# A change to a kernel

A Trainium2 kernel in raw Bass. Each change is traced through the code before it is run; then its result is given, and at the end why.

## The inputs

From the reference program:

~~~python
D_MODEL = 2048
BATCH = 1
SEQ = 256
DEPTH = 1
GRID_W = 64
EPS = 1e-6
ROPE_THETA = 10000.0
DA_HEADS = 4
DA_HEAD_DIM = 128
DA_WIDTH = DA_HEADS * 2 * DA_HEAD_DIM
Q_BLOCK = 128
NA_HEADS = 8
NA_HEAD_DIM = 128
NA_WIDTH = NA_HEADS * NA_HEAD_DIM
NA_KH_MAX = 8
NA_KW = 16
D_FF = 4 * D_MODEL
N_BRANCHES = 2
IN_SPLITS = [DA_WIDTH, DA_WIDTH, DA_WIDTH, NA_WIDTH, NA_WIDTH, NA_WIDTH, N_BRANCHES * D_MODEL]
IN_COLS = sum(IN_SPLITS)
PE_DIM = 256
MIX_WIDTH = D_MODEL
ML_WIDTH = MIX_WIDTH // 2
ML_HEADS = 4
ML_DV = ML_WIDTH // ML_HEADS
ML_DQK = ML_DV // 2
ML_QK = ML_HEADS * ML_DQK
ML_CONV = 4
ML_CHUNK = 64
HG_WIDTH = MIX_WIDTH - ML_WIDTH
HG_EXPAND = 128
HG_HEADS = HG_WIDTH // HG_EXPAND
HG_DV = HG_WIDTH // HG_HEADS
HG_FDIM = HG_HEADS * HG_EXPAND
HG_CHUNK = 64
SPLIT_SIZES = (ML_QK, ML_QK, ML_WIDTH, ML_WIDTH, ML_WIDTH, ML_HEADS, ML_HEADS,
               HG_FDIM, HG_FDIM, HG_WIDTH, HG_WIDTH)
IN_COLS_2 = sum(SPLIT_SIZES)
_drawn_inputs = setup_inputs
def setup_inputs(seed=0):
    out = dict(first_inputs(seed))
    for name, value in second_inputs(seed + 1).items():
        if name != "x":
            out[name + "_2"] = value
    return out
def setup_inputs(seed=0):
    import zlib
    import numpy as np
    out = dict(_drawn_inputs(seed))
    spreads = {}
    factors = {'na_rpb': 3.279,
     'conv_b_2': 8.0,
     'ml_b_i_2': 64.0,
     'ml_norm_w_2': 8.0,
     'hg_lb_2': 3.043,
     'hg_norm_w_2': 5.051,
     'pe_norm_w_2': 40.51}
    for name, (base, spread) in spreads.items():
        noise = np.random.default_rng([zlib.crc32(name.encode()), seed]).standard_normal(out[name].shape)
        drawn = base * np.exp(spread * noise) if base else spread * noise
        out[name] = __import__('jax').numpy.asarray(drawn.astype(out[name].dtype))
    for name, factor in factors.items():
        out[name] = (out[name] * factor).astype(out[name].dtype)
    return out
~~~

## The kernel

This version passes the check below. Parts that the changes do not touch are left out, as marked.

~~~python
from contextlib import ExitStack
import numpy as np
import concourse.bass as bass
from concourse import mybir
F32 = mybir.dt.float32
F32R = mybir.dt.float32r
BF16 = mybir.dt.bfloat16
U8 = mybir.dt.uint8
ALU = mybir.AluOpType
ACT = mybir.ActivationFunctionType
AXX = mybir.AxisListType.X
P = 128
D = 2048
S = 256
EPS = 1e-6
BIG = 1e30
DSC = 128 ** -0.5
NRAW = 3
NSPL = 4
LEAD = 2
KB = 256
# ... lines 22 to 28 stand in the diff
N_DEEP = N_UP + 7
UP_FORMS = (N_UP + 4, N_UP + 5, N_UP + 6, N_UP + 9)
N_DN1 = N_DN + len(DN_ORDER[0])
N_IN2 = N_DN1 + len(DN_ORDER[1])
N_RES = N_IN2 + 68
N_PG = N_RES + 18
N_ALL = N_PG + 16
EARLY = {N_UP: (100, 101, 102), N_IN2: (N_IN2 - 9, N_IN2 - 7, N_IN2 - 3)}
C_MLP, C_N2, C_PE, C_CW, C_CB, C_LB, C_NW, C_IN = 0, 16, 32, 48, 80, 88, 104, 120
IN2_BLOCKS = (("hf", 0, 5128, 512), ("hf", 1, 5640, 512), ("qk", 0, 0, 512), ("qk", 1, 512, 512),
              ("nq", 0, 4096, 344), ("nq", 1, 4440, 344), ("nq", 2, 4784, 344),
              ("hv", 0, 6152, 512), ("hv", 1, 6664, 512), ("vm", 0, 1024, 512), ("vm", 1, 1536, 512),
              ("go", 0, 2048, 512), ("go", 1, 2560, 512), ("z", 0, 3072, 512), ("z", 1, 3584, 512),
              ("g", 0, 7176, 512), ("g", 1, 7688, 512))
LAST = "last"
class Count:
    def __init__(self, sem, step=1):
        self.sem, self.step, self.n, self.at = sem, step, 0, {}
    def on(self, *name):
        self.n += self.step
        self.at[name] = self.n
        return self.sem
    def value(self, name):
        return self.n if name == (LAST,) else self.at.get(name, 0)
class Queue:
    def __init__(self, e):
        self.e, self.past = e, {}
    def wait_ge(self, count, *name):
        v = count.value(name)
        if self.past.get(id(count), 0) < v:
            self.e.wait_ge(count.sem, v)
            self.past[id(count)] = v
# ... lines 61 to 63 left out
def program(nc, x, xt, w_in, w_a, w_b, w_out, w_up, w_down, w_in2, w_out2, w_pg, w_pe, p2,
            cols, lamv, rpb, rows, bif, cos_c, sin_c, nam_c, id_c, lvl_c, caus_c, out):
    with ExitStack() as ctx:
# ... lines 67 to 72 left out
        LO = [sb(f"lo{i}", [P, 2048], F32R) for i in range(NSPL)]
        XS = sb("xs", [P, 2, D])
# ... lines 75 to 97 left out
        s_prod = Count(sem("s_products"))
        s_pe = Count(sem("s_pe_side"))
        s_hi = Count(sem("s_weights_hi"))
        s_lo = Count(sem("s_weights_lo"))
        s_ach = Count(sem("s_act_high"))
        s_act = Count(sem("s_act_side"))
# ... lines 104 to 108 left out
        counts = [s_prod, s_pe, s_hi, s_lo, s_ach, s_act, s_dve, s_pool, s_out, s_out2, *s_raw]
# ... lines 110 to 115 left out
        def m(a, n):
            return M[:, int(a * KB):int(a * KB) + n]
# ... lines 118 to 123 left out
        COS, SIN = t2(64, 64), t2(64.5, 64)
        NAM = m(65, 64)
        TC, TS_ = m(66, 512), m(68, 512)
        R = [m(70, 512), m(72, 512)]
        LAMV = m(76, 512)
        PB = [m(74, 512).rearrange("p (c k) -> p c k", c=2), m(76, 512).rearrange("p (c k) -> p c k", c=2)]
        PT = [m(a, 256).rearrange("p (k q) -> p k q", k=2) for a in (50, 51, 52, 53)]
        PB_TURNED, OB_TURNED, SUB = [m(48, 256), m(49, 256)], [m(54, 256), m(55, 256)], m(56, 256)
        OB = SM[:, 0:256]
        JNK = SM[:, 512:768]
        BI = [m(66, 512), m(68, 512)]
        NP_ = [m(74, 256), m(75, 256)]
        NP_TURNED = [m(70, 256), m(71, 256)]
        NT = [m(76, 512).rearrange("p (k q) -> p k q", k=2), m(78, 512).rearrange("p (k q) -> p k q", k=2)]
        GT = [t2(a, 512) for a in (48, 52, 56, 60, 8, 12, 16, 20)]
        MX = t2(64, 2048)
        TMP = SM[:, 0:512]
        NB = m(0, 2048)
        Y = t2(48, 2048)
        Y2 = t2(64, 2048)
        as2 = lambda z: z.rearrange("p (a c) -> p a c", a=2)
        RIGHT, LENT = Y2[:, :, 1024:2048], as2(XS[:, 1, :])
        HALF = [as2(XS[:, t, :]) for t in range(2)]
        SUMS_OF = {(p, g): ((RIGHT, LENT), (LENT, RIGHT))[g] for p in range(2) for g in range(2)}
        SUMS_OF.update({(2 + s, 0): ((HALF[0] if s % 2 else as2(m(32, 2048))), HALF[1]) for s in range(len(UP_PAIRS))})
        UP_LAST = 1 + len(UP_PAIRS)
        FORM = cut4(SM[:, 0:512])
# ... lines 151 to 157 stand in the diff
        US = [t2(64, 512), t2(76, 512)]
        VM = M[:, 0:2056].rearrange("p (t h c) -> p t h c", t=2, h=4)
        HV, GO = (M[:, a:a + 2048].rearrange("p (t c) -> p t c", t=2) for a in (2056, 4104))
        MGB = m(56, 1024).rearrange("p (h s) -> p h s", h=4)
        QK, HQ, HK, HB, QKR, QKS = g8(32), g8(40), g8(48), g8(56), g8(64), g8(72)
        NQ = t2(16, 1032)
        HVT, REV = m(28, 1024), m(24.25, 128)
        NS = [t2(25, 512), t2(8, 512), t2(12, 512)]
        LG, IG, MG = SM[0:4, 0:256], SM[0:4, 256:512], SM[0:4, 512:768]
        XG, YG, OG = m(25, 256)[0:4, :], m(26, 256)[0:4, :], m(27, 256)[0:4, :]
        CC = ST[:, 64:80].rearrange("p (a t h) -> p a t h", a=2, t=2)
        EB = [m(70, 384), m(72, 384)]
        AB = [m(74, 384), m(75.5, 384)]
        LB, LM = ST[:, 16:24], ST[:, 24:32]
        HW_ = m(64, 1024).rearrange("p (h s) -> p h s", h=4)
        HP = m(68, 1024).rearrange("p (h s) -> p h s", h=4)
        HL, HR = (m(a, 512).rearrange("p (h s) -> p h s", h=4) for a in (68, 70))
        HKT = m(78, 512).rearrange("p (h s) -> p h s", h=4)
        A0 = m(72, 1024).rearrange("p (t h s) -> p t h s", t=2, h=4)
        A1 = m(76, 512).rearrange("p (h s) -> p h s", h=4)
        NF = m(40, 2048)
        PTT = m(34, 512).rearrange("p (k s) -> p k s", k=2)
        E = t2(0, 2048)
        SG = [m(56, 512), m(58, 512)]
        SUMS = [ST[:, 82 + 6 * t:88 + 6 * t] for t in range(2)]
        PIECES = ((0, 256), (256, 768), (768, 1536), (1536, 2048))
        R0 = [ST[:, 2 + t:3 + t] for t in range(2)]
        RS = [ST[:, 60 + t:61 + t] for t in range(2)]
        XT, PRE = m(32, 4096).rearrange("p (k s) -> p k s", k=16), M[:, 32 * KB - 16:32 * KB]
        XSQ = XS.rearrange("p t d -> p (t d)").rearrange("p (k s) -> p k s", k=16)
# ... lines 188 to 195 left out
        def weights(p, k, c):
            return down(2 * p + c, k) if p < 2 else slab(w_up, 512 * (D * (UP_PAIRS[p - 2] + 1 - c) + 4 * k * P), 512)
# ... lines 198 to 217 left out
        seven_at, up_seven = {}, {}
        for j in range(16):
            if j in up_seven:
                continue
            if j not in UP_PAIRS:
                plan("up", j, w_up, 512 * D * j, 16, 512, "r1")
                continue
            p, b0 = 2 + UP_PAIRS.index(j), len(blocks)
            for c in (1, 0):
                up_seven[j + 1 - c] = p, c
                blocks.append(("up", j + 1 - c, 512, []))
            for name in UP_ORDER:
                if name[0] == "S":
                    seven_at[p, 0, int(name[1])] = len(chunks)
                    if name == "S6":
# ... lines 233 to 235 left out
                k, c = int(name[0]), "ab".index(name[1])
# ... lines 237 to 242 left out
        for p in range(2):
            for name in DN_ORDER[p]:
                n = dn_at[p, name] = len(chunks)
                if name[0] in "AB":
                    seven_at[p, "AB".index(name[0]), int(name[1])] = n
                    chunks.append((None, 512, b0 + 2 * p, 0, 0, "seven", (p, "AB".index(name[0]), int(name[1]))))
                    continue
                k, c = int(name[:-1]), "ab".index(name[-1])
# ... lines 251 to 267 left out
        number = {(kind, j): b for b, (kind, j, n, ids) in enumerate(blocks)}
# ... lines 269 to 271 left out
        def freed(b):
            kind, j = blocks[b][:2]
            return s_dve if kind in on_dve or kind == "up" and j in up_seven else s_act
        ahead = {}
        for c in range(LEAD, N_ALL):
            ahead.setdefault(c - (LEAD + 1 if N_DEEP <= c < N_IN2 else LEAD), []).append(c)
        spare = {}
        for first, when in EARLY.items():
            for i, n in enumerate(when):
                ahead[first + i - LEAD].remove(first + i)
                ahead.setdefault(n, []).append(first + i)
        for i, (hi, lo) in enumerate(((8, 16), (24, 32), (40, 68))):
            spare[N_UP + i] = (SPARE[hi], SPARE[lo])
        for i, (hi, lo) in enumerate(((8, 16), (24, 32), (48, 56))):
            spare[N_IN2 + i] = (SPARE[hi], SPARE[lo])
        order = list(range(LEAD)) + [c for n in range(N_ALL) for c in ahead.get(n, ())]
# ... lines 288 to 290 left out
        for c in order:
            if not is_seven(c):
                ring.append(c)
            else:
                p, g, q = chunks[c][6]
                if q == 1:
                    ring.append(seven_at[p, g, 3])
                if q == 5:
                    ring.append(c)
        def free_at(i, c):
            return ring[i] - (N_DEEP <= ring[i] < N_IN2) if N_DEEP <= c < N_DN else i
        lent = [c for c in ring if N_DN <= c < N_IN2 - 8]
        slot_last, raw_slot, raw_past = {}, {}, {}
        for i, c in enumerate(ring):
            z = i if i < NRAW else min(range(NRAW + (c in lent)), key=lambda z: free_at(slot_last[z], c) if z in slot_last else -N_ALL)
            raw_slot[c], raw_past[c] = z, ring[slot_last[z]] if z in slot_last else None
            slot_last[z] = i
        passed, gate = {}, 0
        for c in order:
            mine = [raw_past[z] for z in ([c] if not is_seven(c) else [seven_at[(*chunks[c][6][:2], {1: 3, 5: 5}[chunks[c][6][2]])]] if chunks[c][6][2] in (1, 5) else [])]
            passed[c] = gate = max([gate] + [z - LEAD - (z >= N_DEEP) for z in mine if z is not None])
        def issue_behind(step):
            return min((c for c in order if c >= step and passed[c] > step), key=order.index)
        last_lent = [c for c in ring if raw_slot[c] == NRAW][-1]
        turns = [c for c in order if c not in spare]
        split_at = {c: i for i, c in enumerate(turns)}
        def raw_of(n):
            if is_seven(n) and n not in raw_slot:
                p, g, q = chunks[n][6]
                return SUMS_OF[p, g][int(q == 4)]
            z = RAW[raw_slot[n]] if raw_slot[n] < NRAW else XS[:, 0, :]
            return z[:, 0:4 * chunks[n][1]]
        def hi_of(n):
            z = spare[n][0] if n in spare else HI[split_at[n] % NSPL]
            return z[:, 0:4 * chunks[n][1]]
        def lo_of(n):
            z = spare[n][1] if n in spare else LO[split_at[n] % NSPL]
            return z[:, 0:4 * chunks[n][1]]
# ... lines 329 to 335 stand in the diff
                p, g, q = chunks[n][6]
                if half is not None:
                    slot, h, half = half, 1, None
                    operands.append(("form", p, g, q, slot, h, None, n))
                else:
                    slot = half = DN_SLOT.get(named[n], min(range(4), key=lambda z: last_use[z]))
                    operands.append(("form", p, g, q, slot, 0, last_use[slot], n))
                last_use[slot] = n
                operand_of[n] = len(operands) - 1
                later = [m for m in range(n + 1, N_IN2) if is_seven(m)]
                if half is not None and later:
                    last_use[half] = later[0]
            else:
                k, b = chunks[n][6], chunks[n][2]
                if n not in operand_of:
                    twin = [m for m in range(n + 1, min(n + 3, N_IN2)) if not is_seven(m) and chunks[m][6] == k]
                    slot = DN_SLOT.get(named[n], min(range(4), key=lambda z: last_use[z]))
                    operands.append(("k", k, None, None, slot, None, last_use[slot], n))
                    for z in [n] + twin[:1]:
                        operand_of[z] = len(operands) - 1
                        last_use[slot] = z
        assert [operands[operand_of[N_IN2 - 4 + g]][4] for g in range(4)] == [0, 1, 2, 3], last_use
        cuts_at, forms_at = {}, {}
        for i, o in enumerate(operands):
            cuts_at.setdefault(o[7] - 3, []).append(i)
            if o[0] == "form" and o[3] in (1, 2, 3, 4):
                forms_at.setdefault(max(o[7] - 5, N_DN1 + 1) if o[1] else o[7] - 5, []).append(i)
# ... lines 363 to 377 left out
        up_ends = [blocks[number["up", j]][3][-1] for j in up_seven]
# ... lines 379 to 381 left out
        up_evac = {seven_at[p, 0, 6] + (-1 if c else 1): number["up", j] for j, (p, c) in up_seven.items()}
        side = {}
        deep = [("ut", j) for j in range(16)]
        def beside(n, *step):
            side.setdefault(n, []).append(step)
        turns_of = {j: (6, 7, 12, 16, 28, 32, 36, 40)[i] for i, j in enumerate((0, 1, 2, 3, 6, 7, 8, 9))}
        turns_of.update({("hf", 0): N_IN2 + 4, ("hf", 1): N_IN2 + 8, ("qk", 0): N_IN2 + 12, ("qk", 1): N_IN2 + 16, ("hq", 0): N_IN2 + 24, ("hq", 1): N_IN2 + 28})
# ... lines 389 to 400 left out
        for j in range(2):
            beside(N_IN2 + 7 + 4 * j, "forget", j, 0)
            beside(N_IN2 + 9 + 4 * j, "forget", j, 1)
            beside(N_IN2 + 10 + 4 * j, "forget", j, 2)
            beside(N_IN2 + 11 + 4 * j, "forget", j, 3)
        for i in range(8):
            beside(N_IN2 + 16 + i, "conv", i)
        beside(N_IN2 + 25, "conv", 8)
        for j in range(2):
            beside(N_IN2 + 32 + 4 * j, "turn_v", j)
        beside(N_IN2 + 26, "hg", 0, 0)
        for i, n in enumerate((N_IN2 + 28, N_IN2 + 29, N_IN2 + 31)):
            beside(n, "gate", i)
        for i in range(1, 13):
            beside(N_IN2 + 30 + i, "hg", 0, i)
        for i in range(13):
            beside(N_IN2 + 43 + i, "hg", 1, i)
        beside(N_IN2 + 55, "ml_logs", 0)
        for h in range(6):
            beside(N_IN2 + 56 + h, "ml", h)
        for g in range(2):
            beside(N_IN2 + 62, "ya", g)
        beside(N_IN2 + 76, "p_parts")
        turns_of.update({("mix", g): N_AB + 4 * g + 4 for g in range(3)})
        turns_of.update({("ut", j): blocks[number["up", j]][3][-1] + 2 if j not in up_seven else
                         seven_at[up_seven[j][0], 0, 6] + (1 if up_seven[j][1] else 3) for j in range(16)})
        turns_of.update({("pg", g): N_RES + 4 * g + 4 for g in range(3)})
# ... lines 428 to 438 stand in the diff
        before, behind = {}, {}
        def fill_early(name, e0, last):
            for g in range(3):
                behind.setdefault(e0 + g, []).extend([(name, g, 0), (name, g, 1)])
            for t, (n, tt) in enumerate(last):
                (behind if tt is None else before).setdefault(n if tt is None else (n, tt), []).append((name, 3, t))
        fill_early("heads", N_AB - 4, [(N_AB + 1, None)] * 2)
        fill_early("mix", N_WO - 4, [(N_WO + 2, 1), (N_WO + 3, 0)])
        behind[N_WO - 1] = behind.pop(N_WO - 2)
        fill_early("y", N_RES - 4, [(N_RES + 2, 0), (N_RES + 2, 1)])
        fill_early("pg", N_PG - 5, [])
        for g in range(1, 4):
            before[2 * g - 2, 0] = [("x", g, 0)]
        squares = {1: (0, 1), 3: (2,), 4: (3,)}
        freeing = {"heads": N_AB - 4, "mix": N_WO - 4, "r1": N_UP - 4, "r2": N_IN2 - 4, "y": N_RES - 4, "pg": N_PG - 5}
        def both(j):
            if isinstance(j, tuple):
                own, g = j
                z = m({"mix": 24 + 4 * (g % 2), "ut": 68 + 4 * (g % 2), "pg": 48 + 4 * (g % 2)}.get(own, 4 * g), 1024)
            else:
                i = (j if j < 4 else j - 2) % 4
                z = XS[:, i // 2, 1024 * (i % 2):1024 * (i % 2) + 1024]
            return z.rearrange("p (t c) -> p t c", t=2)
        def turned_to(j, t):
            return both(j)[:, t, :]
        def heads_of(j):
            if isinstance(j, tuple):
                if j[0] in ("mix", "pg"):
                    return m((32 if j[0] == "mix" else 16) + 4 * j[1], 1024).rearrange("p (h s) -> p h s", h=4)
                if j[0] == "ut":
                    return UT[:, 4 * j[1]:4 * j[1] + 4, :]
                z, j = {"hf": HB, "qk": QKR, "hq": HQ}[j[0]], j[1]
            else:
                z = (QT, QT, KT, KT, None, None, QN, QN, KN, KN)[j]
            return z[:, 4 * (j % 2):4 * (j % 2) + 4, :]
        def taken(name, g):
            return freeing[name] + g
        turning = {n for c in EARLY for n in range(c - 3, c + 4)}
        place = {}
        turn = [0]
        held = {}
        turned_rows = {j: nc.dram_tensor(f"turned{i}", (S, 512), F32, kind="Internal").ap() for i, j in enumerate(turns_of)}
        da_p_rows = [nc.dram_tensor(f"da_p{u}", (S, P), F32, kind="Internal").ap() for u in range(8)]
        da_o_rows = [nc.dram_tensor(f"da_o{h}", (S, S), F32, kind="Internal").ap() for h in range(4)]
        na_p_rows = [nc.dram_tensor(f"na_p{h}", (S, S), F32, kind="Internal").ap() for h in range(8)]
        x_rows = [nc.dram_tensor(f"x_rows{t}", (P, D), F32, kind="Internal").ap() for t in range(2)]
        top_rows = nc.dram_tensor("top_rows", (4, S), F32, kind="Internal").ap()
        xt_ = xt[:, 16:].rearrange("p (k s) -> p k s", k=16)
        xv = x.rearrange("(t p) d -> p t d", p=P)
        o_d = out.rearrange("(t p) d -> p t d", p=P)
        def sync(e):
            sp = Queue(e)
            def load(dst, src, *name):
                e.dma_start(dst, src).then_inc(loaded(*name).on(*name), 16)
            def raw(n):
                past = raw_past[n]
                if past is not None:
                    sp.wait_ge(s_lo, "lo", past)
# ... lines 497 to 503 stand in the diff
                    return
                z = raw_of(n) if chunks[n][5] != "p" else raw_of(n).rearrange("p (k c) -> p k c", k=2)
                e.dma_start(z, chunks[n][0]).then_inc(s_raw[raw_slot[n]].on("raw", n), 16)
            def halves_to(dst, p, g, c, *name):
                for a in range(2):
                    e.dma_start(dst[:, a, :], weights(p, 2 * g, c)[:, KB * 4 * a:KB * 4 * (a + 1)]).then_inc(loaded(name[0]).on(*name), 16)
            def seven(n):
                p, g, q = chunks[n][6]
                past = ((p - 2, 0), (p - 1, 0)) if p > 1 else ((p, 0),) * 2 if g else ((p - 1, 1),) * 2
                if q == 0:
                    if p == 2:
                        sp.wait_ge(s_prod, "products", N_UP + 1, 1)
                    elif p == 3:
                        sp.wait_ge(s_act, "xr sq", "r1", 0)
                        sp.wait_ge(s_pe, "unit", "r1", 3, 0)
                        sp.wait_ge(loaded("x kept", 0), "x kept", 0)
                    elif (p, g) == (0, 0):
                        sp.wait_ge(loaded("blocks", ("ut", 14)), "blocks", ("ut", 14))
                    else:
                        sp.wait_ge(s_lo, "lo", seven_at[(*past[0], 6 if p > 1 else 4)])
                    halves_to(SUMS_OF[p, g][0], p, g, 0, "b11", p, g)
                if q == 1:
                    if p == 2:
                        sp.wait_ge(s_act, "xr sq", "r1", 1)
# ... lines 528 to 534 stand in the diff
                    raw(seven_at[p, g, 3])
                if q == 5:
                    raw(n)
            for n in range(3):
                if n == 2:
                    load(XT[:, 4:8, :], xt_[:, 4:8, :], "xt", 1)
                for j in range(4):
                    load(RAW[n][:, 512 * j:512 * j + 512], chunks[n][0][:, 512 * j:512 * j + 512], "first", n, j)
            raw(3)
            for g in range(2, 4):
                load(XT[:, 4 * g:4 * g + 4, :], xt_[:, 4 * g:4 * g + 4, :], "xt", g)
                raw(2 + g)
            raw(6)
            load(COS, cos_c.rearrange("(t p) c -> p t c", p=P), "cos")
            load(SIN, sin_c.rearrange("(t p) c -> p t c", p=P), "sin")
            load(IDN[:, :], id_c[0], "id")
            raw(7)
            load(LAMV, lamv.partition_broadcast(P), "lam")
            def blocks_out(rows_of, t, src, count, *name):
                z = rows_of.rearrange("(c i) k -> i c k", i=32)
                for a in range(4):
                    e.dma_start(z[:, :, t + 32 * a:t + 32 * a + 32], src[32 * a:32 * a + 32, :].rearrange(
                        "p (c k) -> p c k", k=32)).then_inc(count.on(*name), 16)
            for n in order[8:]:
                u, v = n - 31, n - 35
                if 0 <= u < 8:
                    sp.wait_ge(loaded("da p blocks", u % 2), u)
# ... lines 562 to 574 left out
                    sp.wait_ge(s_dve, "da p turned", u)
                    blocks_out(da_p_rows[u], 0, PB_TURNED[u % 2], loaded("da p blocks", u % 2), u)
                u = n - 55
                if 0 <= u < 16 and u % 2:
                    for t in range(2):
                        sp.wait_ge(loaded("na p blocks", t), u - 1 + t)
                    if u >= 5:
                        sp.wait_ge(s_dve, "na v", u // 2 - 2)
                    e.dma_start(NT[u // 2 % 2], na_p_rows[u // 2].rearrange("(k p) q -> p k q", p=P)).then_inc(
                        loaded("na p", u // 2 % 2).on(u // 2), 16)
                u = n - 54
                if 0 <= u < 16:
                    sp.wait_ge(s_dve, "na p turned", u)
                    blocks_out(na_p_rows[u // 2], P * (u % 2), NP_TURNED[u % 2], loaded("na p blocks", u % 2), u)
                if n == 27:
                    load(SUB, rows[0:1, 6144:6400].squeeze(0).partition_broadcast(P), "sub")
                if n == 11:
                    load(COL[:, :], cols, "col")
                    load(NAM, nam_c, "nam")
                    load(LVL[:, :, :, :], lvl_c, "lvl")
                    load(CAU[:, :], caus_c, "cau")
                    load(BIF[:, :], bif, "bif")
                for j, m_ in turns_of.items():
                    if n == (out_at[j] if j in deep else m_ + 6):
                        for t in range(2):
                            sp.wait_ge(s_dve, "turned", j, t)
                        load(turned_rows[j].rearrange("(t p) c -> p t c", p=P), both(j), "blocks", j)
                    if n == (heads_at[j] if j in deep else m_ + 7):
                        sp.wait_ge(loaded("blocks", j), "blocks", j)
# ... lines 604 to 612 stand in the diff
                if n in (71, 73):
                    t = (n - 71) // 2
                    sp.wait_ge(s_pe, "na values", 7)
                    load(XS[:, t, :], xv[:, t, :], "x", t)
                if n == 25:
                    sp.wait_ge(s_dve, "rope", 3, 1)
                    load(BI[0], rpb[0], "bias", 0)
                    load(BI[1], rpb[1], "bias", 1)
                if 55 <= n < 67 and n % 2 == 1:
                    sp.wait_ge(s_dve, "na in", n - 54)
                    load(BI[(n - 55) // 2 % 2], rpb[(n - 55) // 2 + 2], "bias", (n - 55) // 2 + 2)
                if n == 89:
                    sp.wait_ge(s_dve, "atl", "heads", 1, 0)
                    sp.wait_ge(s_dve, "atl", "heads", 1, 1)
                    load(NB, rows[0:1, 0:2048].squeeze(0).partition_broadcast(P), "nb")
                if n == N_UP + 6:
                    for t in range(2):
                        sp.wait_ge(s_dve, "added", "r1", 3, t)
                        load(x_rows[t], XS[:, t, :], "x kept", t)
                if n in (N_IN2 - 1, N_IN2 + 2):
                    t = int(n > N_IN2)
                    sp.wait_ge(s_lo, "lo", (last_lent, dn_at[1, "B6"])[t])
                    load(XS[:, t, :], x_rows[t], "x back", t)
                if n == N_IN2 - 20:
                    sp.wait_ge(s_dve, "cut", operand_of[dn_at[1, "A6"]])
                    load(NB, rows[0:1, 2048:4096].squeeze(0).partition_broadcast(P), "nb2")
                if n == N_IN2 + 20:
                    sp.wait_ge(s_dve, "cut", len(operands) - 1)
                    load(REV, id_c[1], "turn")
                if n == N_IN2 + 69:
                    sp.wait_ge(s_act, "hg sq", 1, 1, 3)
# ... lines 644 to 653 left out
            for t in range(2):
                for c in (0, 2, 3):
                    sp.wait_ge(*((s_act if c < 2 else s_dve), "out", t, c))
                    e.dma_start(o_d[:, t, slice(*PIECES[c])], XS[:, t, slice(*PIECES[c])]).then_inc(s_out.on("out", t, c), 16)
# ... lines 658 to 707 left out
        def scalar(e):
# ... lines 709 to 714 left out
            def high(n):
                if split_before(n) is not None:
                    ac.wait_ge(s_prod, "products", split_before(n), 1)
# ... lines 718 to 734 left out
            def unit(name, g, t):
# ... lines 736 to 741 left out
                if name == "pg" and g < 3:
                    if t == 0:
                        ac.wait_ge(loaded("heads", (name, g)), "heads", (name, g))
                        ac.wait_ge(loaded("col"), "col")
                        ac.wait_ge(s_prod, "products", taken(name, g), 1)
# ... lines 747 to 751 left out
                if name == "heads":
# ... lines 753 to 757 left out
                    ac.wait_ge(s_prod, "products", taken(name, g), t)
                    src = (QT if g < 2 else QN)[:, 4 * (g % 2):4 * (g % 2) + 4, t * P:(t + 1) * P]
                elif name == "mix":
# ... lines 761 to 766 left out
                    ac.wait_ge(s_prod, "products", taken(name, g), t)
                else:
                    ac.wait_ge(s_dve, "unit", name, g, t)
                    ac.wait_ge(s_prod, "products", taken(name, g), t)
# ... lines 771 to 775 left out
            def cut(i):
                if operands[i][6] is not None:
                    ac.wait_ge(s_prod, "products", operands[i][6], 1)
                if i in form_raw:
                    ac.wait_ge(s_dve, "form", i)
                else:
                    for k in kept_in(i):
                        ac.wait_ge(loaded("heads", ("ut", k)), "heads", ("ut", k))
                e.activation(part_of(ATH, i), value_of(i), ACT.Copy).then_inc(s_ach.on("cut hi", i))
            def up_form(q):
                ac.wait_ge(s_dve, "up form", q)
                e.activation(FORMS[:, q - 1, 0, :, :], FORM, ACT.Copy).then_inc(s_ach.on("up form hi", q))
# ... lines 788 to 790 left out
            def da(u):
                if 0 <= u - 4 < 8:
# ... lines 793 to 796 left out
                    act(JNK, mis[:, place.get(("da values", v), 0), 0:S], ACT.Square,
                        accum=ST[:, 28 + 2 * (v % 2):29 + 2 * (v % 2)]).then_inc(s_act.on("da sq", v))
# ... lines 799 to 876 left out
            def hg(q, i):
# ... lines 878 to 893 left out
                if i == 11:
                    for t in range(2):
                        ac.wait_ge(s_dve, "hg take", q, t)
                        for h in range(4):
                            hh = 4 * q + h
                            act(SM[:, 0:128], HV[:, t, hh * P:(hh + 1) * P], ACT.Square,
                                accum=ST[:, 32 + 8 * t + hh:33 + 8 * t + hh]).then_inc(s_act.on("hg sq", q, t, h))
            def ml(h):
                if h >= 2:
                    v = h - 2
                    for t in range(2):
                        ac.wait_ge(s_dve, "ml take", v, t)
                        act(m(77, 256), VM[:, t, v, 0:S], ACT.Square, accum=ST[:, 4 * t + v:4 * t + v + 1]).then_inc(
                            s_act.on("ml end") if (v, t) == (3, 1) else s_act.on("ml sq", v, t))
# ... lines 908 to 910 left out
            def square(b, t):
# ... lines 912 to 914 left out
                else:
                    ac.wait_ge(s_prod, "products", blocks[b][3][-1], t)
# ... lines 917 to 919 left out
            def row_square(name, t):
                ac.wait_ge(s_dve, "added", name, 3, t)
                act((Y if name == "r1" else Y2)[:, t, :], XS[:, t, :], ACT.Square, accum=ST[:, 50 + t:51 + t]).then_inc(
                    s_act.on("xr sq", name, t))
            def turnover(name, n0):
# ... lines 925 to 942 left out
                ac.wait_ge(s_prod, "products", n0 + 2, 1)
                evac(b + 1)
            def evac(b):
                kind, j, n, ids = blocks[b]
                ps = [acc[:, 2 * (b % 2) + t, 0:n] for t in range(2)]
                for t in range(2):
                    cols_ = slice(512 * j, 512 * j + 512)
                    if kind in ("va", "hd", "vn", "gt", "up", "nq", "hf", "qk", "hv", "vm", "go"):
                        ac.wait_ge(s_prod, "products", ids[-1], t)
# ... lines 952 to 965 left out
                    if kind == "wo":
                        ac.wait_ge(s_prod, "products", ids[-1], t)
# ... lines 968 to 971 left out
                    if kind == "up":
                        us, src = US[stage_of[j]][:, t, :], ps[t]
                        ac.wait_ge(s_pool, "r1")
                        for i in range(j):
                            if stage_of[i] == stage_of[j]:
                                ac.wait_ge(s_dve, "turned", ("ut", i), t)
# ... lines 978 to 981 left out
                        act(us, us, ACT.Square).then_inc(s_act.on("up sq", j, t))
# ... lines 983 to 1002 left out
                    if kind in ("z", "g"):
                        sg = m(78, 512) if t == 0 else SM[:, 0:512]
                        ac.wait_ge(s_prod, "products", ids[-1], t)
                        if (kind, j) == ("z", 0):
                            ac.wait_ge(s_act, "hg sq", 1, 1, 3)
# ... lines 1008 to 1011 left out
                    if kind == "res":
                        ac.wait_ge(s_dve, "evac", b, t)
                        act(JK2, XS[:, t, cols_], ACT.Square, accum=ST[:, 40 + 4 * t + j:41 + 4 * t + j]).then_inc(
                            s_act.on("res sq", j, t))
                    if kind == "pe":
                        ac.wait_ge(s_prod, *(("products", ids[-1], 1) if j % 2 and t else ("e products", j, t)))
# ... lines 1018 to 1020 left out
                    if kind == "pg":
                        ac.wait_ge(s_prod, "products", ids[-1], t)
# ... lines 1023 to 1027 left out
                        act(JK2, XS[:, t, cols_], ACT.Square, scale=D ** -0.5, accum=SUMS[t][:, j:j + 1]).then_inc(
                            s_act.on("out sq", j, t))
            def finish(b):
                for t in range(2):
                    ac.wait_ge(s_prod, "products", N_ALL - 1, t)
# ... lines 1033 to 1037 left out
                    for h in range(2):
                        ac.wait_ge(s_dve, "gated", 3, t, h)
                        act(JK2[:, 0:256], XS[:, t, 1536 + 256 * h:1792 + 256 * h], ACT.Square, scale=D ** -0.5,
                            accum=SUMS[t][:, 3 + h:4 + h]).then_inc(s_act.on("last sq", t, h))
                    for c in range(2):
# ... lines 1043 to 1045 left out
                        act(XS[:, t, o], XS[:, t, o], ACT.Copy, scale=ST[:, 48 + t:49 + t]).then_inc(s_act.on("out", t, c))
                    ac.wait_ge(s_act, "out", t, 1)
                    e.dma_start(o_d[:, t, slice(*PIECES[1])], XS[:, t, slice(*PIECES[1])]).then_inc(s_out2.on("out", t), 16)
# ... lines 1049 to 1069 left out
            for n in range(N_ALL):
# ... lines 1071 to 1090 left out
                for g in squares.get(n, ()):
                    if g:
                        ac.wait_ge(loaded("xt", g), "xt", g)
                    act(XSQ[:, 4 * g:4 * g + 4, :], XT[:, 4 * g:4 * g + 4, :], ACT.Square).then_inc(s_act.on("x sq", g))
# ... lines 1095 to 1110 left out
                if n - 1 in UP_FORMS:
                    up_form(1 + UP_FORMS.index(n - 1))
                for p in range(UP_LAST + 1):
                    g = int(p < 2)
                    if n == (seven_at[p, g, 5] if p < 2 else seven_at[p, g, 4]):
                        ac.wait_ge(s_lo, "lo", seven_at[p, g, 4])
                        if p == 0:
                            ac.wait_ge(loaded("blocks", ("ut", 15)), "blocks", ("ut", 15))
                        ac.wait_ge(s_prod, "products", seven_at[p, g, 0], 1)
                        act(mix_of(p, 0, 0), mis[:, place.get(("shared", p, 0), 0), :], ACT.Copy).then_inc(s_act.on("shared", p))
        def vector(e):
# ... lines 1122 to 1135 left out
            def low(n):
                hi, lo, raw = hi_of(n), lo_of(n), raw_of(n)
                if is_seven(n):
                    hi, lo, raw = as2(hi), as2(lo), raw if n not in raw_slot else as2(raw)
                dv.wait_ge(s_hi, "hi", n)
                if split_before(n) is not None:
                    dv.wait_ge(s_prod, "products", split_before(n), 1)
                e.tensor_tensor(lo, raw, hi.bitcast(F32), ALU.subtract).then_inc(s_lo.on("lo", n))
# ... lines 1144 to 1147 left out
            def first(n, j):
                h, l, w = (z[n][:, 512 * j:512 * j + 512] for z in (HI, LO, RAW))
                dv.wait_ge(s_hi, "hi first", n, j)
                e.tensor_tensor(l, w, h.bitcast(F32), ALU.subtract).then_inc(s_lo.on(*(("lo first", n, j) if j < 3 else ("lo", n))))
# ... lines 1152 to 1184 left out
            def form(i):
                p, g, q = operands[i][1:4]
                if q == 1:
                    if p:
                        dv.wait_ge(s_act, "square", number["dn", 1], 1)
                    for k in (2 * g, 2 * g + 1):
                        dv.wait_ge(loaded("heads", ("ut", k)), "heads", ("ut", k))
# ... lines 1192 to 1198 left out
            def up_form(q):
# ... lines 1200 to 1202 left out
                if q in (1, 4):
# ... lines 1204 to 1206 left out
                    tt(FORM, FORM, rest, ALU.add).then_inc(s_dve.on("up form", q))
                if q == 2:
                    stt(FORM, FORM, -1.0, h11, ALU.mult, ALU.subtract).then_inc(s_dve.on())
                    tt(FORM, FORM, l11, ALU.subtract).then_inc(s_dve.on("up form", q))
                if q == 3:
                    tt(FORM, FORM, h12, ALU.add).then_inc(s_dve.on())
                    tt(FORM, FORM, l12, ALU.add).then_inc(s_dve.on("up form", q))
            def up_form_low(q):
                dv.wait_ge(s_ach, "up form hi", q)
                tt(FORMS[:, q - 1, 1, :, :], FORM, FORMS[:, q - 1, 0, :, :].bitcast(F32), ALU.subtract).then_inc(s_dve.on("up cut", q))
            def sums(n):
                p, g, q = chunks[n][6]
                x, y = SUMS_OF[p, g]
                b22, b21 = seven_at[p, g, 3], seven_at[p, g, 5]
                dv.wait_ge(s_lo, "lo", n)
# ... lines 1222 to 1231 left out
            def mixed(p):
                p5, p6, p7 = (mis[:, place.get(("shared", p, i), 0), :] for i in (1, 2, 4))
                dv.wait_ge(s_act, "shared", p)
                dv.wait_ge(s_prod, "products", seven_at[p, int(p < 2), 4], 1)
# ... lines 1236 to 1240 left out
            def add_row(name, g, t):
                y, n = (Y, N_UP - 1) if name == "r1" else (Y2, N_IN2 - 1)
                o = XS[:, t, 512 * g:512 * g + 512]
# ... lines 1244 to 1257 left out
            def da(u):
                if 0 <= u - 4 < 8:
                    v = u - 4
                    b = 28 + 2 * (v % 2)
                    dv.wait_ge(s_act, "da sq", v)
# ... lines 1263 to 1293 left out
            def turn(j):
# ... lines 1295 to 1303 left out
                if own in ("mix", "ut", "pg") and i >= 2:
                    dv.wait_ge(loaded("blocks", (own, i - 2)), "blocks", (own, i - 2))
                for t in range(2):
                    if own == "ut":
                        dv.wait_ge(s_act, "up sq", i, t)
# ... lines 1309 to 1314 left out
                    elif own in ("mix", "pg"):
                        src = (MX if own == "mix" else XS)[:, t, 512 * i:512 * i + 512]
                    else:
                        src = {"hf": NS[0], "qk": NS[1 + i % 2], "ut": US[stage_of.get(i, 0)]}[own][:, t, :]
# ... lines 1319 to 1434 left out
            def hg(q, i):
# ... lines 1436 to 1510 left out
                if i == 12 and q == 1:
                    dv.wait_ge(s_act, "hg sq", 1, 1, 3)
# ... lines 1513 to 1561 left out
            def mix_last(t):
                b = number["dn", 3]
                dv.wait_ge(s_prod, "products", N_IN2 - 1, t)
# ... lines 1565 to 1574 left out
            def turnover(name, n0):
# ... lines 1576 to 1613 left out
                dv.wait_ge(s_act, "xr sq", name, 0)
                unit_low(name, 3, 1)
                dv.wait_ge(s_act, "xr sq", name, 1)
                mean(52 if name == "r1" else 60, ST[:, 50:52], 2, D, name)
                low(n0 + 5)
            def evac(b):
# ... lines 1620 to 1622 left out
                for t in range(2):
                    if kind == "rope":
                        v = ps[t].rearrange("p (g c) -> p g c", c=64)
                        c, s = (z[:, t:t + 1, :].broadcast_to([P, 8, 64]) for z in (COS, SIN))
                        dv.wait_ge(s_prod, "products", ids[-1], t)
# ... lines 1628 to 1635 left out
                    if kind == "a":
                        dv.wait_ge(s_prod, "products", ids[-1], t)
                        dv.wait_ge(s_act, "sig", j)
                        tt(MX[:, t, cols_], ps[t], GT[j][:, t, :], ALU.mult).then_inc(s_dve.on("evac", b, t))
                    if kind == "b":
                        o = MX[:, t, cols_]
                        dv.wait_ge(s_prod, "products", ids[-1], t)
# ... lines 1643 to 1663 left out
                    if kind == "up" and j in up_seven:
                        p, c = up_seven[j]
                        o = mix_of(p, t, c)
                        dv.wait_ge(s_prod, "products", ids[-1], t if c else 1)
                        tt(o, ps[t], o, ALU.subtract if c else ALU.add).then_inc(s_dve.on("evac", b, t))
                    if kind == "dn" and j < 3:
                        o = Y2[:, t, cols_]
                        dv.wait_ge(s_prod, "products", ids[-1], t)
                        tt(o, ps[t], o, ALU.subtract if j == 1 else ALU.add).then_inc(s_dve.on("evac", b, t))
                    if kind == "res":
                        o = XS[:, t, cols_]
                        dv.wait_ge(s_prod, "products", ids[-1], t)
# ... lines 1676 to 1679 left out
            def gated(j, t, b):
                o = XS[:, t, 512 * j:512 * j + 512]
# ... lines 1682 to 1685 left out
            def weighed(j, t):
                o = XS[:, t, 512 * j:512 * j + 512]
                dv.wait_ge(s_act, "out sq", j, t)
                dv.wait_ge(loaded("nf"), "nf")
                tt(o, o, NF[:, 512 * j:512 * j + 512], ALU.mult).then_inc(s_dve.on("weighed", j, t))
            def finish(b):
                for t in range(2):
                    r = ST[:, 48 + t:49 + t]
                    for h in range(2):
                        x_, g_ = XS[:, t, 1536 + 256 * h:1792 + 256 * h], SG[t][:, 256 * h:256 * h + 256]
# ... lines 1696 to 1698 left out
                    l = XS[:, t, slice(*PIECES[3])]
                    tt(SG[t], l, NF[:, slice(*PIECES[3])], ALU.mult).then_inc(s_dve.on("out weighed", t))
                    dv.wait_ge(s_act, "last sq", t, 1)
# ... lines 1702 to 1704 left out
                    for c in (2, 3):
                        o = XS[:, t, slice(*PIECES[c])]
# ... lines 1707 to 1729 left out
            for n in range(N_ALL):
# ... lines 1731 to 1737 left out
                for p in range(2, UP_LAST + 1):
                    if n == seven_at[p, 0, 4] + 1:
# ... lines 1740 to 1756 left out
                if n - 1 in UP_FORMS:
                    up_form_low(1 + UP_FORMS.index(n - 1))
                if n in UP_FORMS:
                    up_form(1 + UP_FORMS.index(n))
                for p in range(2):
                    if n == seven_at[p, 1, 6]:
# ... lines 1763 to 1767 left out
                for g in squares.get(n, ()):
                    if g:
                        dv.wait_ge(s_act, "x sq", g)
# ... lines 1771 to 1782 left out
                if last:
# ... lines 1784 to 1787 left out
                    if n == N_PG - 1:
                        units([("pg", 3, 0), ("pg", 3, 1)])
                        dv.wait_ge(s_act, "res sq", 3, 1)
# ... lines 1791 to 1797 left out
        def tensor(e):
# ... lines 1799 to 1821 left out
            def unit(name, g, t):
# ... lines 1823 to 1835 left out
                src = MX if name == "mix" else XS if name != "y" else HV
# ... lines 1837 to 1843 left out
            def products(n, t):
# ... lines 1845 to 1854 left out
                if n > 2:
                    pe.wait_ge(s_lo, "lo", n)
# ... lines 1857 to 1864 left out
                for j in range(4):
                    if n in (1, 2) and t == 0:
                        pe.wait_ge(s_lo, *(("lo first", n, j) if j < 3 else ("lo", n)))
# ... lines 1868 to 1873 left out
                r.then_inc(s_prod.on("products", n, t))
            def seven(n):
# ... lines 1876 to 1893 left out
                pe.wait_ge(s_lo, "lo", n)
                if p < 2:
                    pe.wait_ge(s_dve, "cut", operand_of[n])
                elif 1 <= q <= 4:
                    pe.wait_ge(s_dve, "up cut", q)
# ... lines 1899 to 1904 left out
                r.then_inc(s_prod.on("products", n, 1))
            def first():
                hv, lv = (z(0).rearrange("p (k c) -> p k c", c=512) for z in (hi_of, lo_of))
                for j in range(4):
# ... lines 1909 to 1916 left out
                    pe.wait_ge(s_lo, *(("lo first", 0, j) if j < 3 else ("lo", 0)))
                    for t in range(2):
                        r = mm(acc[:, t, :], a[t], lv[:, j, :], False, False)
                        if j == 3:
                            r.then_inc(s_prod.on("products", 0, t))
# ... lines 1922 to 1964 left out
            def gate(i):
# ... lines 1966 to 1972 left out
                if i == 2:
                    z = take(("gate turn",), s_dve, "cc")
                    pe.wait_ge(s_act, "gate out")
                    for a, src in enumerate((IG, LG)):
# ... lines 1977 to 2024 left out
            def ml(h):
# ... lines 2026 to 2030 left out
                if 1 <= h < 5:
# ... lines 2032 to 2036 left out
                    for t in range(2):
                        i = take(("ml values", v, t), s_dve, "ml take", v, t)
                        pairs = [(0, a_[:, 0:128])] if t == 0 else [(0, a_[:, 128:256]), (1, a_[:, 256:384])]
                        for z, (k, l) in enumerate(pairs):
                            r = mm(mis[:, i, 0:S + 1], l, VM[:, k, v, :], z == 0, z == len(pairs) - 1)
                        r.then_inc(s_pe.on("ml values", v, t))
            def e_products(n, i):
# ... lines 2044 to 2046 left out
                pe.wait_ge(s_lo, "lo", n)
                pe.wait_ge(s_dve, "p parts")
                c = slice(512 * i, 512 * i + 512)
                for t in range(2):
# ... lines 2051 to 2057 left out
                    r.then_inc(s_prod.on(*(("products", n, 1) if i and t else ("e products", j, t))))
# ... lines 2059 to 2171 left out
~~~

## The check

Each version is built for the chip and then run in the instruction-level simulator with its race detector on. The run must end, and the outputs must be finite and agree with the reference within bounds. A version can fail by a data race, a semaphore race, a deadlock, NaN or inf, wrong values, a read of memory that it has not written, or a refusal by the build. The simulator fills memory that was never written with NaN and refuses most reads of bytes that still belong to an earlier tile. The race detector takes semaphore waits and drains, with what follows from them, as order. Queue order serves between TensorE's matmuls and transposes, except in the row-tile case below; on another engine it does not order a compute instruction's write after an earlier compute instruction's read, whatever the distance. It also counts as data races, when nothing orders them, two engines on one PSUM bank and 32-partition quadrant, reads included; two matmuls from different row tiles of one tiling mode into one bank and quadrant; and two Pool instructions in which different Q7 cores both read or both write the same 16 partitions, the cores being counted from each operand's start partition. A wait on an engine's compute instruction covers its earlier compute instructions. Most reads of SBUF or PSUM bytes last written under another tensor's name are refused, padding included.

## Change 1, to the kernel above

~~~diff
--- before.py
+++ after.py
@@ -22,7 +22,7 @@
 DN_ORDER = ("6a 6b 7a 7b 4a 4b A0 5a A1 5b A2 8a A3 8b A4 9a A5 9b A6 10a B0 10b B1 11a B2 11b B3 12a B4 12b B5 13a B6 14a 15a 13b 14b 15b".split(),
             "6a 6b 7a A0 7b A1 4a A2 4b A3 5a A4 5b A5 8a A6 8b B0 9a B1 9b B2 10a B3 10b B4 11a B5 12a B6 13a 14a 15a 11b 12b 13b 14b 15b".split())
 DN_SLOT = {(0, "5a"): 1, (0, "A2"): 2}
-UP_PAIRS = (2, 5, 8, 11, 13)
+UP_PAIRS = (2, 4, 7, 9, 12, 14)
 UP_ORDER = "S0 2b S1 2a S2 S3 3b S4 S5 3a S6".split()
 N_W, N_AB, N_WO, N_UP = 0, 80, 96, 112
 N_DN = N_UP + 64 + 3 * len(UP_PAIRS)
@@ -151,7 +151,7 @@
         def mix_of(p, t, c):
             if p < 2:
                 return Y2[:, t, 1024 * p + 512 * c:1024 * p + 512 * c + 512]
-            return (XS[:, 1, :] if p == UP_LAST else m(40, 2048))[:, 1024 - 1024 * c + 512 * t:1536 - 1024 * c + 512 * t]
+            return m(40, 2048)[:, 1024 - 1024 * c + 512 * t:1536 - 1024 * c + 512 * t]
         C22 = m(40, 1024).rearrange("p (t c) -> p t c", t=2)
         JK2 = SM[:, 0:512]
         UT = m(0, 64 * S).rearrange("p (k s) -> p k s", k=64)
@@ -329,7 +329,7 @@
         def split_before(n):
             return None if n in spare or split_at[n] < NSPL else turns[split_at[n] - NSPL]
         operands, operand_of = [], {}
-        last_use = [N_DN - 4 + i for i in range(4)]
+        last_use = [N_DN - len(UP_ORDER) + UP_ORDER.index(name) for name in ("S0", "S6", "2a", "3a")]
         half, named = None, {n: z for z, n in dn_at.items()}
         for n in range(N_DN, N_IN2):
             if is_seven(n):
@@ -428,11 +428,9 @@
         for j, n in turns_of.items():
             beside(n, "turn", j)
         out_at, heads_at = ({j: issue_behind(turns_of[j] + i) for j in deep} for i in (0, 2))
-        for j in (8, 9):
-            heads_at["ut", j] = issue_behind(seven_at[UP_LAST, 0, 6] - LEAD + 1)
-        for j in (10, 11):
-            heads_at["ut", j] = issue_behind(turns_of["ut", 12])
-        heads_at["ut", UP_PAIRS[-1] - 1] = issue_behind(max(turns_of["ut", UP_PAIRS[-1] - 1], seven_at[UP_LAST, 0, 1]) + 2)
+        late = seven_at[UP_LAST, 0, 6] + 2
+        for i, j in enumerate((8, 9, 10, 11, 12, 13, 14, 15)):
+            heads_at["ut", j] = issue_behind(max(late + i, turns_of["ut", j] + 2))
         first = seven_at[0, 0, 0]
         j = "ut", UP_PAIRS[-1] + 1
         out_at[j] = min(out_at[j], first, key=order.index)
@@ -497,7 +495,7 @@
                     if is_seven(past):
                         sp.wait_ge(s_dve, "sum", chunks[past][6][:2], {3: "T3", 5: "T4"}[chunks[past][6][2]])
                 elif raw_slot[n] == NRAW:
-                    sp.wait_ge(s_lo, "lo", seven_at[UP_LAST - 1, 0, 6])
+                    sp.wait_ge(s_lo, "lo", seven_at[UP_LAST, 0, 6])
                 if is_seven(n):
                     p, g, q = chunks[n][6]
                     e.dma_start(raw_of(n), weights(p, 2 * g + 1, int(q == 3))).then_inc(s_raw[raw_slot[n]].on("raw", n), 16)
@@ -528,7 +526,7 @@
                         sp.wait_ge(s_pe, "unit", "r1", 3, 1)
                         sp.wait_ge(loaded("x kept", 1), "x kept", 1)
                     elif (p, g) == (0, 0):
-                        sp.wait_ge(s_act, "up sq", UP_PAIRS[-1] + 1, 1)
+                        sp.wait_ge(s_lo, "lo", seven_at[UP_LAST, 0, 4])
                     else:
                         sp.wait_ge(s_lo, "lo", seven_at[(*past[1], 4 if p > 1 else 6)])
                     halves_to(SUMS_OF[p, g][1], p, g, 1, "b12", p, g)
@@ -604,9 +602,9 @@
                         if j in (("ut", 8), ("ut", 9)):
                             sp.wait_ge(s_lo, "lo", seven_at[UP_LAST, 0, 6])
                         if j in (("ut", 10), ("ut", 11)):
-                            sp.wait_ge(s_act, "up sq", 12, 1)
-                        if j == ("ut", UP_PAIRS[-1] - 1):
-                            sp.wait_ge(s_prod, "products", seven_at[UP_LAST, 0, 1], 1)
+                            sp.wait_ge(s_act, "up sq", 15, 1)
+                        if j in deep and j[1] > 11:
+                            sp.wait_ge(s_prod, "products", seven_at[UP_LAST, 0, 4], 1)
                         z = turned_rows[j].rearrange("(a i) (h c k) -> c i h a k", i=32, c=4, k=32)
                         for c in range(4):
                             load(heads_of(j)[32 * c:32 * c + 32].rearrange("p h (a k) -> p h a k", k=32), z[c], "heads", j)
~~~

### Trace

1. The hunks in diff order.
 - `UP_PAIRS` goes from 5 to 6 pairs, (2,3), (4,5), (7,8), (9,10), (12,13), (14,15). Singles become 0, 1, 6, 11. `N_DN`, `UP_LAST`, `SUMS_OF`, `up_seven` and the turn steps follow.
 - `mix_of` uses `m(40, 2048)` for every up pair; the last no longer uses `XS[:, 1, :]`.
 - `last_use` for the four operand slots is taken from positions of S0, S6, 2a, 3a.
 - `heads_at` for ut 8..15 is rebuilt from `late`.
 - The lent raw slot `XS[:, 0, :]` waits on "lo" of `seven_at[UP_LAST, 0, 6]`.
 - The load of LENT for (0,0) waits on "lo" of the last pair's S4.
 - Head loads: ut 10 and 11 wait on "up sq" 15; ut 12..15 wait on products of the last S4.

2. Numbers. `N_DN = 112 + 64 + 18 = 194`, `UP_LAST = 7`. The last pair is the final group of 11 chunks: S0=183, 2b=184, S1=185, 2a=186, S2=187, S3=188, 3b=189, S4=190, S5=191, 3a=192, S6=193. For the first down part, 6a=194, 6b=195, 7a=196, 7b=197, 4a=198, 4b=199, A0=200, 5a=201, A1=202, 5b=203, A2=204, 8a=205, A3=206. In the old version `N_DN` was 191, and block 15 was a single after pair (13,14).

3. `mix_of`. UT slices 10 and 11 are units 40..47, the same bytes as `m(40, 2048)`. Can a head load overwrite an unread mix? The load waits on `"up sq", 15, 1`. Block 15 has c=0 and is evacuated at 194, after block 14 at 192, so this is the last reader of the mix. Closed.

4. Lent slot. `SUMS_OF[7,0]` has s=5, odd, so it is (`HALF[0]`, `HALF[1]`). S6 reads index 0 (`int(q == 4)`), which is `XS[:, 0, :]`. Its last reader is `low(193)`, itself behind "hi" of 193. Chunk 194 takes the untouched lent slot and waits for that. Closed. S4 reads `HALF[1]` = LENT, and the (0,0) load of LENT waits on "lo" of 190. Any later reads of that sum by Vector would be in left-out lines of `sums`; the wait covers S4 itself.

5. Heads of ut 12..15 go to units 48..63. Where `FORMS` lies is left out. If it lies there, its last product is S4, since `pe.wait_ge(s_dve, "up cut", q)` covers q 1..4. The new wait on products of 190 covers that, and those products come before the evacuation of 14 and 15 in any case.

6. The (0,0) load of RIGHT. `Y2` is units 64..79, so RIGHT is units 68..71 and 76..79. `both(("ut", 14))` is `m(68, 1024)`, units 68..71. The unchanged line in `seven` for q == 0 is `sp.wait_ge(loaded("blocks", ("ut", 14)), "blocks", ("ut", 14))`. The increment comes from the sync queue's own DMA, `load(turned_rows[j]..., both(j), "blocks", j)`, issued when `n == out_at[j]`. Is that DMA issued before n=200?

7. Which outputs are pulled forward? `j = "ut", UP_PAIRS[-1] + 1` was ("ut", 14) and is now ("ut", 15). Then `out_at[j] = min(out_at[j], first, key=order.index)` with first = 200 moves ut 15 only. Block 14 keeps `issue_behind(turns_of["ut", 14])`. It has c=1, so its turn is `193 + 1 = 194`.

8. `issue_behind(194)` wants the first c in `order` with c >= 194 and `passed[c] > 194`. Gates are `z - 2 - 1 = z - 3` for z >= `N_DEEP` (119), so z must be at least 198.
 Ring around the boundary: 184, 188 (entered at S1), 186, 189, 191, 192, 194, 195, 196, 197, 198, 199, 201, 206 (entered at A1=202), 203.
 Slot reuse by `free_at`: at the end of the up part the three raw slots hold 189, 191 and 192. Then 194 takes the lent slot. For c >= `N_DN` the key is the ring index, so it is first-in first-out: 195 after 189, 196 after 191, 197 after 192, 198 after 194, 199 after 195, 201 after 196, 206 after 197, 203 after 198.
 Gates: passed[198]=191, passed[199]=192, passed[200]=192 (A0 has an empty list), passed[201]=193, passed[202]=194, passed[203]=195. The test is strict, so 202 fails and the result is 203.

9. Could `order` put 203 before 200? Between `N_DEEP` and `N_IN2`, `ahead` issues c at step c-3, in rising order. `EARLY` moves only chunks at `N_UP` and `N_IN2`, the latter to steps near `N_IN2 - 9`. So 200 precedes 203.

10. Does the old arithmetic confirm the need for the pull? Old ut 14 turned at 186+3=189. The old ring gives 198 after 193, so passed[198]=190 and out_at was 198, one behind old A0=197. The `min` moved it to 197, ahead of the wait. The new version has the same problem for ut 14 (203 against 200), and the `min` is spent on ut 15.

11. Consequence. At n=200 the sync queue reaches A0, having issued the output of ut 15 but not of ut 14. It then waits for the count of blocks ut 14, which only its own DMA at n=203 can complete. The mapping inside `loaded` is left out. If ut 14 and ut 15 shared a count, the target would include the later DMA too and still could not be met. `value` returns 0 for a name not yet registered, which would drop the wait if the program were traced once. But many waits name increments traced later (sync waiting on `s_lo`, `s_dve`), so names must be known from an earlier pass over the queues. That pass is in left-out lines.

12. Can anything else free the queue? The weight DMAs after 200 are issued by this same stalled queue, so Tensor, Vector and Scalar run out of weights and stop. The Trainium skill's hang page names an unsatisfiable set of semaphore waits as a usual cause.

13. Remaining places. `last_use` gives 183, 193, 186, 192: whether those chunks were the last in their `ATH` slots depends on left-out aliasing. Ut 8 has `issue_behind(195)` = 205 (past 199, gate 196), after its output DMA at 203, so the head loads add no cycle. Scalar's wait on blocks ut 15 at A5 is met by the early output.

14. Weighing. The self-wait at A0 holds on every schedule, since the wait and the increment sit on one in-order queue in the wrong order. The other replaced waits examined close as far as printed. The forecast is a deadlock, with the sync queue stopped at chunk 200. The remaining doubt is the left-out tracing pass and the left-out body of `loaded`.

Verdict before the run: it deadlocks (chance of passing: 7 in 100).

### Result

The version deadlocked.

~~~text
DeadlockException: Deadlock detected!
simulate(): machine quiescent with 6 timeline(s) still parked — deadlock:
  Core 0: SP waits for an instruction of its own.
  Core 0: SP is stuck at I-870 (DMACopy, kernel.py:507): s_load_blocks_ut_14 (Sem215) is 0 and must be >= 16. SP I-878 (DMACopy, kernel.py:490) would add 16, but comes 6 instructions after this wait, on the same engine.
  Core 0: DVE is stuck at I-5512 (EventSemaphore, just before kernel.py:1141): s_weights_hi (Sem102) is 209 and must be >= 210. ACT I-2587 (Activation, kernel.py:729) would add 1, but ACT is stuck at it; 171 more instructions would add to it.
  Core 0: PL is stuck at I-1374 (EventSemaphore, just before kernel.py:663): s_dve_side (Sem106) is 505 and must be >= 618. DVE I-5517 (TensorTensor, kernel.py:1125) would add 1, but comes 3 instructions after I-5512, where DVE is stuck; 528 more instructions would add to it.
  Core 0: PE is stuck at I-12141 (EventSemaphore, just before kernel.py:1799): s_weights_lo (Sem103) is 209 and must be >= 210. DVE I-5513 (TensorTensor, kernel.py:1141) would add 1, but comes 1 instruction after I-5512, where DVE is stuck; 171 more instructions would add to it.
  Core 0: ACT is stuck at I-2587 (Activation, kernel.py:729): s_load_b11 (Sem190) is 192 and must be >= 224. SP I-870 (DMACopy, kernel.py:507) would add 16, but SP is stuck at it; 7 more instructions would add to it.
~~~

## Trying a fix

Steps 10 and 11 found it: `s_load_blocks_ut_14` stays 0 because SP's I-878 follows I-870. Blocks 14 and 15 both need the early output. Step 13 missed another cycle: the new `last_use` gives A0 slot 1, so 5a's `cut`, also slot 1, awaits product 202; product 201 awaits that cut.

~~~diff
--- before.py
+++ after.py
@@ -22,5 +22,5 @@
 DN_ORDER = ("6a 6b 7a 7b 4a 4b A0 5a A1 5b A2 8a A3 8b A4 9a A5 9b A6 10a B0 10b B1 11a B2 11b B3 12a B4 12b B5 13a B6 14a 15a 13b 14b 15b".split(),
             "6a 6b 7a A0 7b A1 4a A2 4b A3 5a A4 5b A5 8a A6 8b B0 9a B1 9b B2 10a B3 10b B4 11a B5 12a B6 13a 14a 15a 11b 12b 13b 14b 15b".split())
-DN_SLOT = {(0, "5a"): 1, (0, "A2"): 2}
+DN_SLOT = {(0, "7a"): 1, (0, "4a"): 2, (0, "5a"): 1, (0, "A2"): 2}
 UP_PAIRS = (2, 4, 7, 9, 12, 14)
 UP_ORDER = "S0 2b S1 2a S2 S3 3b S4 S5 3a S6".split()
@@ -433,6 +433,6 @@
             heads_at["ut", j] = issue_behind(max(late + i, turns_of["ut", j] + 2))
         first = seven_at[0, 0, 0]
-        j = "ut", UP_PAIRS[-1] + 1
-        out_at[j] = min(out_at[j], first, key=order.index)
+        for j in (("ut", UP_PAIRS[-1]), ("ut", UP_PAIRS[-1] + 1)):
+            out_at[j] = min(out_at[j], first, key=order.index)
         before, behind = {}, {}
         def fill_early(name, e0, last):
~~~

Both outputs now precede A0's load, and their `turned` waits need only steps 194 and 196. Slots 0, 1, 2, 3 go to 6a, 7a, 4a and A0 as in the passing version, so later choices and the assertion hold. The new risk is 7a's cut at step 193 awaiting product 193, which should need nothing later. Left-out aliasing of `FORMS` or of the staging tiles could still hide a race. Chance of passing: 69 in 100.

The patched version passed the check.

The run confirms that the patch cures the wait at A0; it was not run on a chip. The `DN_SLOT` hunk was not tested alone, and that product 201 awaits 5a's cut rests on left-out lines. All pairs stay; 7a's cut now awaits product 193 instead of 186, and 4a's cut product 186 instead of 192.

## Why change 1 failed

A DMA whose completion its own in-order queue awaits has to be issued ahead of that wait. Here the wait is the one on the fixed name `("ut", 14)` in `seven`. Before the change the last pair was 13 and 14, so `UP_PAIRS[-1] + 1` named that same block and the `min` moved its output from 198 to 197.

A chip would hang too: the Trainium skill's DMA page puts a DMA's semaphore wait on the issuing sequencer before dispatch.

The trace in hindsight. The forecast was right, by the true cause. Steps 6 to 8 decided it, with step 11 drawing the consequence.

Step 13 has two false statements. "after its output DMA at 203" is wrong: ut 8 turns at 159, and 203 is where ut 14's output falls. "Scalar's wait on blocks ut 15 at A5" is wrong: `g = int(p < 2)` makes it B5, chunk 224, not 210.

The result settles step 11's doubts: ut 14 has its own semaphore, and the wait is not dropped. Step 13 also left the operand slots to left-out aliasing, though the printed loop already puts 5a into the slot that A0 holds for A1. No run showed that clash by itself, because the patched version mends both places. Whether `sums` has the later readers of step 4, and the place of `FORMS` in step 5, still rest on left-out lines; the patched version's pass gives no finding against them.

To carry over. When a change to a block grouping moves a derived index such as `UP_PAIRS[-1] + 1`, compare it with every hard-coded name such as `("ut", 14)`, and work out the issue step of each DMA that its own queue waits for. When it changes the values that a slot choice sorts by, as in `last_use`, replay the choice beside the hard-coded slots of `DN_SLOT`.
